# A change to a kernel

A Trainium2 kernel in raw Bass. Each change is traced through the code before it is run; then its result is given, and at the end why.

## The inputs

From the reference program:

~~~python
D_MODEL = 1024
BATCH = 1
SEQ = 512
DEPTH = 2
N_MIXERS = 2
N_CONV = (DEPTH + 1) // 2
N_ATTN = DEPTH // 2
CONV_WIDTH = 31
N_HEADS = 16
HEAD_DIM = D_MODEL // N_HEADS
BLOCK_Q = 128
PEER_HEADS = 8
PEER_DQ = 256
PEER_DQH = PEER_DQ // 2
N_KEYS = 128
N_EXPERTS = N_KEYS * N_KEYS
PEER_TOPK = 16
PEER_CHUNK = 128
ADA_CHUNKS = 6
EPS = 1e-6
kernel_name = 'hybrid_conv_stickbreak_peer_adaln'
_drawn_inputs = setup_inputs
def setup_inputs(seed: int = 0) -> dict:
    key = jax.random.key(seed)
    ks = jax.random.split(key, 24)
    D = D_MODEL
    n = jax.random.normal
    f = jnp.float32
    inv = D ** -0.5
    return {
        'x': n(ks[0], (BATCH, SEQ, D), f),
        'c': n(ks[1], (BATCH, D), f),
        'ada_w': n(ks[2], (DEPTH, D, ADA_CHUNKS * D), f) * (0.5 * inv),
        'ada_b': n(ks[3], (DEPTH, ADA_CHUNKS * D), f) * 0.01,
        'norm_mix_g': 1.0 + 0.02 * n(ks[4], (DEPTH, D), f),
        'norm_ffn_g': 1.0 + 0.02 * n(ks[5], (DEPTH, D), f),
        'cv_w_in': n(ks[6], (N_CONV, D, 2 * D), f) * inv,
        'cv_b_in': n(ks[7], (N_CONV, 2 * D), f) * 0.01,
        'cv_w_dw': n(ks[8], (N_CONV, CONV_WIDTH, D), f) * CONV_WIDTH ** -0.5,
        'cv_b_dw': n(ks[9], (N_CONV, D), f) * 0.01,
        'cv_ln_g': 1.0 + 0.02 * n(ks[10], (N_CONV, D), f),
        'cv_ln_b': n(ks[11], (N_CONV, D), f) * 0.01,
        'cv_w_out': n(ks[12], (N_CONV, D, D), f) * inv,
        'cv_b_out': n(ks[13], (N_CONV, D), f) * 0.01,
        'sb_w_qkv': n(ks[14], (N_ATTN, D, 3 * N_HEADS * HEAD_DIM), f) * inv,
        'sb_w_o': n(ks[15], (N_ATTN, N_HEADS * HEAD_DIM, D), f) * (N_HEADS * HEAD_DIM) ** -0.5,
        'pk_w_q': n(ks[16], (DEPTH, D, PEER_HEADS * PEER_DQ), f) * inv,
        'pk_keys': n(ks[17], (DEPTH, PEER_HEADS, 2, N_KEYS, PEER_DQH), f) * PEER_DQH ** -0.5,
        'pk_u': n(ks[18], (DEPTH, N_EXPERTS, D), f) * inv,
        'pk_v': n(ks[19], (DEPTH, N_EXPERTS, D), f),
        'final_g': 1.0 + 0.02 * n(ks[20], (D,), f),
    }
def setup_inputs(seed=0):
    import zlib
    import numpy as np
    out = dict(_drawn_inputs(seed))
    spreads = {}
    factors = {'norm_mix_g': 2.736,
     'cv_b_in': 4.221,
     'cv_b_dw': 3.205,
     'cv_ln_g': 2.922,
     'cv_ln_b': 4.126,
     'cv_b_out': 3.014,
     'final_g': 2.939}
    for name, (base, spread) in spreads.items():
        noise = np.random.default_rng([zlib.crc32(name.encode()), seed]).standard_normal(out[name].shape)
        drawn = base * np.exp(spread * noise) if base else spread * noise
        out[name] = __import__('jax').numpy.asarray(drawn.astype(out[name].dtype))
    for name, factor in factors.items():
        out[name] = (out[name] * factor).astype(out[name].dtype)
    return out
~~~

## The kernel

This version passes the check below. Parts that the changes do not touch are left out, as marked.

~~~python
from contextlib import ExitStack, contextmanager
import concourse.bass as bass
from concourse import mybir
F32 = mybir.dt.float32
I32 = mybir.dt.int32
U32 = mybir.dt.uint32
ALU = mybir.AluOpType
ACT = mybir.ActivationFunctionType
AX = mybir.AxisListType
P = 128
D = 1024
SEQ = 512
DEPTH = 2
KB = D // P
TILES = SEQ // P
HALF = 2 * P
WIDTH = 31
HEADS = 16
HD = D // HEADS
PAIRS = HEADS // 2
PH = 8
NK = 128
TOPK = 16
PICKS = PH * TOPK
# ... lines 25 to 31 left out
UR = 8
VR = 4
BATCH = 8
BATCHES = PICKS // BATCH
ROUNDS = 2
ROUND = NK // ROUNDS
GROUP = 8
GROUPS = HALF // GROUP
SPARE = 2
# ... lines 41 to 75 left out
class Steps:
    def __init__(self, engine, sem, met):
        self.engine, self.sem, self.met, self.count, self.static = engine, sem, met, 0, 0
    def apart(self):
        self.engine.sem_inc(self.met, 1)
    def __call__(self, instruction):
        instruction.then_inc(self.sem, 1)
        self.count = self.count + 1
        self.static += 1
        self.engine.wait_ge(self.sem, self.count)
    def behind(self, instruction):
        instruction.then_inc(self.sem, 1)
        self.engine.wait_ge(self.sem, self.count)
        self.count = self.count + 1
        self.static += 1
    def free(self, instruction):
        instruction.then_inc(self.sem, 1)
        self.count = self.count + 1
        self.static += 1
    def settle(self):
        self.engine.wait_ge(self.sem, self.count)
# ... lines 97 to 105 left out
def build(nc, a, out):
    with ExitStack() as ctx:
# ... lines 108 to 111 left out
        def sem(name):
            return ctx.enter_context(nc.semaphore(name))
        x = sb("x", [P, TILES, D])
        mod_rows = sb("mod_rows", [P, 3 * D])
        g1_row = mod_rows[:, 0:D]
        g2_row = sb("g2_row", [P, D])
        u_rows = sb("u_rows", [P, UR, D])
        v_rows = sb("v_rows", [P, VR, D])
        weights = sb("weights", [P, 2, CHUNK])
        h_rows = sb("h_rows", [P, 2, D])
        h_t = sb("h_t", [P, KB, HALF])
        scratch = sb("scratch", [P, 3 * D])
        region = sb("region", [P, (SPARE + ROUND) * HALF])
# ... lines 125 to 137 left out
        eps_col = sb("eps_col", [P, 1])
        sumsq = sb("sumsq", [P, 2, 2])
        root = sb("root", [P, 2, 2])
        rstd = sb("rstd", [P, 2, 2])
        iota_keys = sb("iota_keys", [P, NK])
        pick_idx = sb("pick_idx", [P, 2, PICKS])
        pick_gate = sb("pick_gate", [P, 2, 2, PICKS])
        pick_key = sb("pick_key", [P, 2, 2, PICKS])
        idx_now = sb("idx_now", [P, 2, 2, BATCH], I32)
        dots = sb("dots", [P, PICKS])
        acts = sb("acts", [P, PICKS])
# ... lines 149 to 159 left out
        xn = scratch[:, 0:D]
        qs = scratch[:, D:2 * D].rearrange("p (s n) -> p s n", s=2)
        y_tmps = scratch[:, 2 * D:3 * D].rearrange("p (c n) -> p c n", c=2)
        y_tmp = scratch[:, 2 * D + 512:3 * D]
        hot2 = scratch[:, 0:2 * GROUP * NK].rearrange("p (s t n) -> p s t n", s=2, t=GROUP)
        hot1 = scratch[:, 2 * GROUP * NK:2 * GROUP * (NK + ROUND)].rearrange("p (s t n) -> p s t n", s=2, t=GROUP)
        y = mod_rows[:, 0:D]
        pick_t = mod_rows[:, D:D + 3 * HALF].rearrange("p (m t) -> p m t", m=3)
        e_act = mod_rows[:, 2 * D:2 * D + 2 * HALF].rearrange("p (s t) -> p s t", s=2)
        ada_slots = [v_rows[:, i:i + 2, :].rearrange("p r n -> p (r n)") for i in range(0, VR, 2)]
        spare_slots = [region[:, at:at + CHUNK] for at in (0, 2048, 4336, 6384, 12800, 14848)]
        now = ([weights[:, i, :] for i in range(2)] +
               [u_rows[:, i:i + 2, :].rearrange("p r n -> p (r n)") for i in range(0, UR, 2)] + ada_slots)
        sub_keys = u_rows[:, 0:2, :].rearrange("p r n -> p (r n)")
        scores = [u_rows[:, 2:6, :].rearrange("p r n -> p (r n)").rearrange("p (t n) -> p t n", t=2),
                  v_rows[:, 0:4, :].rearrange("p r n -> p (r n)").rearrange("p (t n) -> p t n", t=2)]
        h_w = u_rows[:, 6:8, :].rearrange("p r n -> p (r n)").rearrange("p (k t) -> p k t", k=KB)
        columns_of = [h_t, h_w]
        keys_t = region[:, 0:4096].rearrange("p (k t) -> p k t", k=KB)
        values = region[:, 4096:8192].rearrange("p (t n) -> p t n", t=TILES)
        q_t = region[:, 8192:10240].rearrange("p (k t) -> p k t", k=KB)
        room = [[region[:, 10240 + i * 2048:10240 + (i + 1) * 2048] for i in range(3)],
                [r.rearrange("p r n -> p (r n)") for r in (u_rows[:, 2:4, :], v_rows[:, 0:2, :], u_rows[:, 4:6, :])]]
        beta_of, stay_of = ([r[i].rearrange("p (e t n) -> p e t n", e=2, t=2) for r in room] for i in (0, 2))
        a_t_of = [r[1].rearrange("p (e j q) -> p e j q", e=2, q=HALF) for r in room]
        PAST = WIDTH - 1
        LONG = PAST + SEQ
        u_t = region[:, 0:KB * LONG].rearrange("p (k t) -> p k t", k=KB)
        c_ts = [region[:, 4336 + i * 2048:6384 + i * 2048].rearrange("p (k t) -> p k t", k=KB) for i in range(2)]
# ... lines 189 to 195 stand in the diff
        gates_1 = region[:, 0:ROUND * HALF].rearrange("p (q i r) -> p q i r", i=ROUND, r=QUAD)
        out_e = [ps(f"out_e{i}") for i in range(4)]
        acc = [ps("acc0"), ps("acc1")]
        mid = [ps("mid0"), ps("mid1")]
        turned = [acc[0], acc[1], mid[1]]
# ... lines 201 to 205 left out
        first_banks = [mid, [acc[1], out_e[3]]]
        first_turned = [out_e[2:4], acc]
        mean, var = out_e[1][:, 0:HALF], out_e[2][:, 0:HALF]
# ... lines 209 to 211 left out
        cols_in, b_out_in, final_in, keys_in = map(sem, ("cols_in", "b_out_in", "final_in", "keys_in"))
        x_in = [sem(f"x_in{h}") for h in range(2)]
        consts_ready = sem("consts_ready")
        weights_in = [sem(f"weights_in{i}") for i in range(2)]
        bias_in = sem("bias_in")
        now_in = [sem(f"now_in{i}") for i in range(NOW)]
        now_used = sem("now_used")
        ada_in = [sem(f"ada_in{i}") for i in range(2)]
        late_in = [sem(f"late_in{i}") for i in range(2)]
        late_used = sem("late_used")
        spare_in = [sem(f"spare_in{i}") for i in range(SPARES)]
        acc_full, acc_free, ada_used = sem("acc_full"), sem("acc_free"), sem("ada_used")
        c_silu_ready, c_pad_ready, strips_ready, ada_full, ada_ready, cols_full, rows_full, mod_ready, rows_ready, back_full = map(
            sem, ("c_silu_ready", "c_pad_ready", "strips_ready", "ada_full", "ada_ready", "cols_full", "rows_full", "mod_ready",
                  "rows_ready", "back_full"))
        root_ready, rstd_ready, xn_ready, xn_t_full, h_t_ready, h_rows_ready = map(
            sem, ("root_ready", "rstd_ready", "xn_ready", "xn_t_full", "h_t_ready", "h_rows_ready"))
        conv_ready, mean_full, centred, squared, var_full, dev_ready, normed, silu_ready = map(
            sem, ("conv_ready", "mean_full", "centred", "squared", "var_full", "dev_ready", "normed", "silu_ready"))
        scores_full, scores_ready = map(sem, ("scores_full", "scores_ready"))
        found, looked_up, best_ready, exp_ready, picks_ready = map(
            sem, ("found", "looked_up", "best_ready", "exp_ready", "picks_ready"))
        masked = sem("masked")
        z_full, sigs_ready, a_ready, a_t_full, a_t_ready, o_full, o_ready = map(
            sem, ("z_full", "sigs_ready", "a_ready", "a_t_full", "a_t_ready", "o_full", "o_ready"))
        u_in = [sem(f"u_in{i}") for i in range(UR)]
        v_in = [sem(f"v_in{i}") for i in range(VR)]
        u_used, v_used = sem("u_used"), sem("v_used")
        dots_ready, gelu_ready, acts_ready, x_dense, x_gather = map(
            sem, ("dots_ready", "gelu_ready", "acts_ready", "x_dense", "x_gather"))
        utab_in = [sem(f"utab_in{i}") for i in range(2)]
        vtab_in = [sem(f"vtab_in{i}") for i in range(2)]
        picks_t_full, picks_t_ready, hots_ready, hots_marked, hots_weighed, gates_full, gates_ready = map(
            sem, ("picks_t_full", "picks_t_ready", "hots_ready", "hots_marked", "hots_weighed", "gates_full", "gates_ready"))
        e_dots_full, e_gelu_ready, e_act_ready, vtab_used = map(
            sem, ("e_dots_full", "e_gelu_ready", "e_act_ready", "vtab_used"))
# ... lines 248 to 253 stand in the diff
        def full(stage, l, h, i):
            return NUMBER[stage, l, h, i] + 1
        def free(stage, l, h, i):
            return CREDIT + NUMBER[stage, l, h, i] + 1
        def half_no(l, h):
# ... lines 259 to 261 left out
        def normed_rows(h, which, tt):
            return h_rows[:, tt, :] if which and h else xn
        N_NORMS = 4 * 2 * DEPTH
        PK = {(l, h): half_no(l, h) * 8 for l in range(DEPTH) for h in range(2)}
        quarters = [slice(0, KB // 2), slice(KB // 2, KB)]
# ... lines 267 to 270 left out
        def _(sp):
            sp.dma_start(cols[:, :], a["cols"]).then_inc(cols_in, 16)
            src = {("ada", 0): a["ada0"], ("ada", 1): a["ada1"], ("glu", 0): a["w_in"], ("out", 0): a["w_out"],
                   ("pk", 0): a["pk0"], ("qkv", 1): a["w_qkv"], ("out", 1): a["w_o"], ("pk", 1): a["pk1"]}
            def load(n):
                stage, l, h, i = CHAIN[n]
                if (stage, l, h) == ("qkv", 1, 1) and i in AHEAD:
                    sp.wait_ge(vtab_used, l * NK - 1 + n % 2)
                elif n >= 2:
                    sp.wait_ge(acc_full, n - 1)
                else:
                    sp.wait_ge(now_used, n + 1)
                sp.dma_start(weights[:, n % 2, :], src[stage, l][i, :, :]).then_inc(weights_in[n % 2], 16)
            def load_ada(l, i):
                n = OF_ADA[l, i]
                sp.wait_ge(*((ada_used, n - 1) if n >= 2 else (now_used, NOW)))
                sp.dma_start(ada_slots[n % 2], src["ada", l][i, :, :]).then_inc(ada_in[n % 2], 16)
            def load_late():
                for n in range(LATE):
                    if n < 2:
                        sp.wait_ge(acc_full, AHEAD_AT - 1 + (AHEAD_AT + n) % 2)
                    else:
                        sp.wait_ge(late_used, n - 1)
                    sp.dma_start(weights[:, n % 2, :], a["ada1"][ADA_CHUNKS - LATE + n, :, :]).then_inc(late_in[n % 2], 16)
            def tables(l):
                def u_in_(i, s):
                    sp.dma_start(weights[:, s, 0:D], a["u_t"][bass.ds(i + l * NK, 1), :, :].rearrange("a p n -> p (a n)")
                                 ).then_inc(utab_in[s], 16)
                def v_in_(i, s):
                    sp.dma_start(weights[:, s, D:2 * D], a["pk_v"][bass.ds((i + l * NK) * NK, NK), :]).then_inc(vtab_in[s], 16)
                for s in range(2):
                    if l == 0:
                        sp.wait_ge(late_used, LATE - 1 + s)
                    else:
                        sp.wait_ge(acc_full, len(CHAIN) - 1 + (len(CHAIN) + s) % 2)
                    u_in_(s, s)
                    v_in_(s, s)
                sp.wait_ge(e_dots_full, dense_no(l, 0) + 1)
                u_in_(2, 0)
                def pair(i, more):
                    for s in range(2):
                        n = i * 2 + s + dense_no(l, 0)
                        if s == 0 or more:
                            sp.wait_ge(e_dots_full, n)
# ... lines 315 to 322 stand in the diff
                             ).then_inc(x_in[h], 16)
            for i in range(NOW):
                sp.dma_start(now[i], a["ada0"][i, :, :]).then_inc(now_in[i], 16)
                if i == 1:
                    sp.dma_start(ada_bias[:, :], a["ada_b"][0, :].rearrange("(i n) -> i n", n=NC)).then_inc(bias_in, 16)
                if i == 3:
                    load_x(0)
            for n in range(len(CHAIN)):
# ... lines 331 to 336 left out
                if at == ("glu", 0, 0, 1):
                    sp.dma_start(sub_keys, a["keys0"]).then_inc(keys_in, 16)
                    sp.dma_start(b_out_row, a["b_out"].rearrange("(o n) -> o n", o=1)).then_inc(b_out_in, 16)
                if at == ("glu", 0, 1, 4):
                    sp.wait_ge(ada_full, 2)
                    sp.dma_start(ada_bias[:, :], a["ada_b"][1, :].rearrange("(i n) -> i n", n=NC)).then_inc(bias_in, 16)
                if at[:3] == ("pk", 0, 1) and at[3] < SPARES:
                    sp.dma_start(spare_slots[at[3]], a["ada1"][ADA_CHUNKS - LATE - SPARES + at[3], :, :]).then_inc(spare_in[at[3]], 16)
                if n + 1 == AHEAD_AT:
                    load_late()
                    tables(0)
                if at == ("qkv", 1, 0, QKV[5]):
# ... lines 349 to 358 stand in the diff
        def _(pool):
            steps = Steps(pool, pool_steps, pool_waits_met)
            steps(nc.gpsimd.memset(ident[:, :], 0.0))
            steps(nc.gpsimd.affine_select(out=ident[:, :], in_=ident[:, :], compare_op=ALU.not_equal, fill=1.0,
                                          base=0, pattern=[[-1, P]], channel_multiplier=1))
# ... lines 364 to 371 left out
            steps(nc.gpsimd.memset(ones_mean[:, :], 1.0 / D))
            steps(nc.gpsimd.iota(iota_keys[:, :], pattern=[[1, NK]], base=0, channel_multiplier=0,
                                 allow_small_or_imprecise_dtypes=True))
            nc.gpsimd.memset(eps_col[:, :], EPS).then_inc(consts_ready, 1)
            pool.sem_inc(u_used, U_CREDIT)
            pool.sem_inc(v_used, V_CREDIT)
            def stage_indices(q, b, par, dst):
                steps(nc.gpsimd.tensor_copy(idx_now[:, dst, par, :], pick_idx[:, q % 2, bass.ds(b * BATCH, BATCH)]))
            def u_row(q, b, par, r):
                pool.wait_ge(u_used, (b + q * BATCHES) * BATCH + (r + 1 + U_CREDIT - UR))
                steps.apart()
                nc.gpsimd.indirect_dma_start(u_rows[:, r, :], None, a["pk_u"], bass.IndirectOffsetOnAxis(
# ... lines 384 to 389 left out
            def indices(q, b, par, dst):
                pool.wait_ge(*((u_used, (b + q * BATCHES) * BATCH + (1 + U_CREDIT - BATCH)) if dst == 0 else
# ... lines 392 to 402 left out
            def look_up(l, h, head):
# ... lines 404 to 406 left out
                here = slice(head * TOPK, (head + 1) * TOPK)
                pool.wait_ge(found, number + 1)
                steps(copy(top_f[:, :, :, :], top_i[:, number % 3]))
                for tc in range(4):
                    lists = chosen[:, :, tc * TOPK:(tc + 1) * TOPK]
                    steps.free(tt_op(lists, lists, top_f[:, tc // 2, tc % 2, :].unsqueeze(2).to_broadcast([P, TOPK, TOPK]), ALU.mult))
                steps.settle()
                left = TOPK
                while left > 2:
                    left //= 2
                    steps(tt_op(chosen[:, 0:left], chosen[:, 0:left], chosen[:, left:2 * left], ALU.add))
                steps(tt_op(best_of[:, :, :, :].rearrange("p t c i -> p (t c i)"), chosen[:, 0], chosen[:, 1], ALU.add))
                if h:
                    steps(ts_op(pre_idx[:, :, :], best_of[:, :, 0, :], float(NK), float(l * NK * NK), ALU.mult, ALU.add))
                    last = tt_op(pick_idx[:, :, here], pre_idx[:, :, :], best_of[:, :, 1, :], ALU.add)
# ... lines 422 to 435 left out
            for q in range(2 * DEPTH):
# ... lines 437 to 445 left out
                    indices(q, 0, 0, 0) if q else stage_indices(q, 0, 0, 0)
                    for r in range(BATCH):
                        u_row(q, 0, 0, r)
                with steps.loop(BATCHES // 2 - 1, 4) as i:
                    for par in range(2):
# ... lines 451 to 456 stand in the diff
            pe.sem_inc(scores_ready, CREDIT)
            pe.sem_inc(gates_ready, CREDIT)
            pe.sem_inc(gates_full, CREDIT)
            pe.wait_ge(consts_ready, 1)
            def chunk_in(stage, l, h, i):
# ... lines 462 to 465 left out
            def by_token(stage, l, h, i, lhs, bias=None):
                w, to = chunk_in(stage, l, h, i)
                for tt in range(2):
                    if bias is not None:
                        nc.tensor.matmul(to[:, tt * NC:(tt + 1) * NC], ones_row[0:1, :], bias[0:1, i * NC:(i + 1) * NC],
                                         start=True, stop=False)
                    for k in range(KB):
                        last = nc.tensor.matmul(to[:, tt * NC:(tt + 1) * NC], lhs(k, tt), w[:, k * NC:(k + 1) * NC],
                                                start=k == 0 and bias is None, stop=k == KB - 1)
# ... lines 475 to 496 left out
            def first_turn(tt):
                pe.wait_ge(xn_ready, tt + 1)
                for g in range(2):
                    for j in range(4):
                        k = 4 * g + j
                        last = nc.tensor.transpose(first_turned[tt][g][:, j * P:(j + 1) * P], xn[:, k * P:(k + 1) * P], ident[:, :])
# ... lines 503 to 513 left out
            def beside(stage, l, h, i):
                for layer, n in BESIDE.get((stage, l, h, i), ()):
                    at = OF_ADA[layer, n]
                    pe.wait_ge(ada_in[at % 2], 16 * (at // 2 + 1))
                    ada_chunk(n, ada_slots[at % 2], out_e[1 - layer], n == (0 if layer else NOW)).then_inc(ada_used, 1)
# ... lines 519 to 529 left out
            def spread_rows(l, halves, banks):
                if l and halves[0] == 0:
                    pe.wait_ge(x_dense, 2 * l)
                    pe.wait_ge(x_gather, l)
                for i in halves:
# ... lines 535 to 603 left out
            def first_attention():
# ... lines 605 to 639 left out
                pe.wait_ge(rows_ready, 4 * DEPTH)
# ... lines 641 to 699 left out
            def peer(l):
# ... lines 701 to 711 left out
                def clear(c):
                    nc.tensor.matmul(out_e[c][:, :], zero_row[0:1, :], zero_row[0:1, 0:1].to_broadcast([1, 512]), start=True, stop=False)
# ... lines 714 to 716 left out
                def first_gates(i, s):
# ... lines 718 to 721 left out
                    for t in range(GROUP):
                        first = t if t < GROUP // 2 else t - 1
                        last = nc.tensor.matmul(first_banks[s][t // 4][:, t % 4 * NK:(t % 4 + 1) * NK], hot2[:, s, t, :],
# ... lines 725 to 742 left out
                    last.then_inc(e_dots_full, 1)
                def v_block(pair, s, stop=False):
                    pe.wait_ge(vtab_in[s], pair * 16 + (dense_no(l, 0) // 2 + 1) * 16)
                    pe.wait_ge(e_act_ready, pair * 2 + (dense_no(l, 0) + s + 1))
                    for tt in range(2):
# ... lines 748 to 753 stand in the diff
                    for s in range(2):
                        first_gates(i, s)
                pe.wait_ge(gates_ready, (l * ROUNDS + 1) * GROUPS + CREDIT)
                clear(3)
                with pe.Fori(0, ROUND // 4) as i:
# ... lines 759 to 764 left out
                with pe.Fori((ROUNDS - 1) * ROUND // 2, NK // 2 - 1) as pair:
# ... lines 766 to 768 left out
                u_block(NK // 2 - 1, 1)
                v_block(NK // 2 - 1, 0)
                v_block(NK // 2 - 1, 1, True)
            pe.wait_ge(c_pad_ready, 1)
            for i in range(NOW):
                pe.wait_ge(now_in[i], 16)
                ada_chunk(i, now[i], out_e[0], i == 0).then_inc(now_used, 1)
                if i >= NOW - 2:
                    first_turn(i - (NOW - 2))
            ada_bias_in(0, out_e[0])
# ... lines 779 to 786 left out
            for i in range(8):
                by_channel("glu", 0, 1, i)
                beside("glu", 0, 1, i)
                if i == 1:
                    ada_bias_in(1, out_e[1])
# ... lines 792 to 797 left out
                if i >= 4:
                    spread_rows(0, (i - 4,), [out_e[3], mid[0]])
# ... lines 800 to 815 left out
            for n in range(SPARES):
                pe.wait_ge(spare_in[n], 16)
                ada_chunk(ADA_CHUNKS - LATE - SPARES + n, spare_slots[n], out_e[0], False)
            for n in range(LATE):
                pe.wait_ge(late_in[n % 2], 16 * (n // 2 + 1))
                ada_chunk(ADA_CHUNKS - LATE + n, weights[:, n % 2, :], out_e[0], False).then_inc(late_used, 1)
            ada_bias_in(2, out_e[0])
            spread_columns(2, acc[1])
            peer(0)
            norm(1, 1, 0, lambda: spread_rows(1, range(2), out_e))
            normed_columns(1, 1, 0)
            project(1, 0, 1)
            norm(1, 0, 0, lambda: spread_rows(1, range(2, 4), out_e))
# ... lines 829 to 849 left out
        def _(act):
# ... lines 851 to 854 left out
            def roots(h, t, ready=lambda tt: None):
# ... lines 856 to 858 left out
                nc.scalar.activation(root[:, h, :], sumsq[:, h, :], ACT.Sqrt, scale=1.0 / D, bias=eps_col[:, :]).then_inc(root_ready, 1)
            def scaled(h, which, tt):
                nc.scalar.activation(normed_rows(h, which, tt), x[:, 2 * h + tt, :], ACT.Copy, scale=rstd[:, h, tt:tt + 1]).then_inc(xn_ready, 1)
            def squares(l, h, which):
                if which:
                    act.wait_ge(acc_free, free("out", l, h, 3))
                elif l == 0:
                    act.wait_ge(x_in[h], 16)
                    if h:
                        act.wait_ge(xn_t_full, 4)
                elif h:
                    act.wait_ge(x_gather, l)
                roots(h, 2 * h, (lambda tt: act.wait_ge(x_dense, 2 * l - 1 + tt)) if l and not (which or h) else lambda tt: None)
# ... lines 872 to 887 left out
            def take_quarter(h, which, tt, g, bank):
                for j in range(4):
                    k = 4 * g + j
                    last = nc.scalar.activation(columns_of[h][:, k, tt * P:(tt + 1) * P], bank[:, j * P:(j + 1) * P],
                                                ACT.Identity, scale=mod_cols[:, 2 * which + 1, k:k + 1],
                                                bias=mod_cols[:, 2 * which, k:k + 1])
# ... lines 894 to 900 left out
            def glu(h, i):
# ... lines 902 to 904 left out
                nc.scalar.activation(u_t[:, i, PAST + h * HALF:PAST + (h + 1) * HALF], acc[m % 2][:, 0:HALF], ACT.Identity,
                                     bias=col("b_in", i)).then_inc(acc_free, 1)
            def square_dev(h):
                for n, blocks in enumerate(quarters):
                    act.wait_ge(centred, 2 * h + n + 1)
                    nc.scalar.activation(c_sq[:, blocks, :], c_ts[h][:, blocks, :], ACT.Square).then_inc(squared, 1)
            def deviation(h):
                act.wait_ge(var_full, h + 1)
                nc.scalar.activation(ln_rstd, var, ACT.Sqrt, bias=eps_col[:, :]).then_inc(dev_ready, 1)
            def silu(h):
                for n, blocks in enumerate(quarters):
                    act.wait_ge(normed, 2 * h + n + 1)
                    for k in range(blocks.start, blocks.stop):
                        last = nc.scalar.activation(c_ts[h][:, k, :], c_ts[h][:, k, :], ACT.Silu, scale=col("ln_g", k),
                                                    bias=col("ln_b", k))
                    last.then_inc(silu_ready, 1)
            def take(h, j, kind):
# ... lines 922 to 927 left out
                nc.scalar.activation(to, two, ACT.Copy).then_inc(acc_free, 1)
            def first_attention():
                def sigmoids(pair):
                    for e in range(2):
                        for tt in range(2):
                            n = (tt + 1) * P
                            act.wait_ge(z_full, 4 * pair + 3 + e)
                            for to, sign in ((stay_of, -1), (beta_of, 1)):
                                last = nc.scalar.activation(to[pair % 2][:, e, tt, 0:n], out_e[2 * e][:, tt * P:tt * P + n], ACT.Sigmoid,
                                                            scale=sign * HD ** -0.5)
# ... lines 938 to 946 left out
                def pair_out(pair):
                    act.wait_ge(o_full, pair + 1)
                    nc.scalar.activation(q_t[:, pair, :], mid[pair % 2][:, 0:HALF], ACT.Copy).then_inc(o_ready, 1)
# ... lines 950 to 960 left out
            def second_attention():
                def sigmoids(pair):
                    for e in range(2):
                        for tt in range(2):
                            n = keys_seen(tt)
                            act.wait_ge(z_full, UNITS + 4 * pair + 2 * tt + e + 1)
                            for to, sign in ((stay_of, -1), (beta_of, 1)):
                                last = nc.scalar.activation(to[pair % 2][:, e, tt, 0:n], out_e[2 * e + tt][:, 0:n], ACT.Sigmoid,
                                                            scale=sign * HD ** -0.5)
# ... lines 970 to 978 left out
                def pair_out(pair):
                    act.wait_ge(o_full, PAIRS + pair + 1)
                    nc.scalar.activation(q_t[:, pair, :], mid[0][:, 0:HALF], ACT.Copy).then_inc(o_ready, 1)
# ... lines 982 to 990 left out
            def take_q(l, h, i):
                act.wait_ge(acc_full, full("pk", l, h, i))
                nc.scalar.activation(qs[:, i % 2, :], acc[NUMBER["pk", l, h, i] % 2][:, :], ACT.Copy).then_inc(acc_free, 1)
            def take_scores(l, h, i, bank=None):
                act.wait_ge(scores_full, PK[l, h] + i + 1)
                nc.scalar.activation(scores[h][:, :, i * (2 * NK):(i + 1) * (2 * NK)],
                                     (mid[i % 2] if bank is None else bank)[:, :].rearrange("p (t n) -> p t n", t=2), ACT.Copy
# ... lines 998 to 1009 left out
            def take_back(l, tt):
                act.wait_ge(back_full, 2 * l + tt + 1)
                for c in range(2):
                    last = nc.scalar.activation(h_rows[:, tt, c * 512:(c + 1) * 512], out_e[2 + c][:, :], ACT.Copy)
# ... lines 1014 to 1023 left out
            def peer(l):
                act.wait_ge(picks_t_full, l + 1)
                nc.scalar.activation(pick_t[:, 0:2, :].rearrange("p m t -> p (m t)"), mid[0][:, :], ACT.Copy)
                nc.scalar.activation(pick_t[:, 2, :], mid[1][:, 0:HALF], ACT.Copy).then_inc(picks_t_ready, 1)
                exps(l, 1)
                def take_gates(g, i, s):
                    act.wait_ge(gates_full, i * 2 + ((l * ROUNDS + g) * GROUPS + s + 1 + CREDIT))
                    if g == 0:
                        for c, bank in enumerate(first_banks[s]):
                            last = nc.scalar.activation(
                                gates_0[:, :, bass.ds(i * (2 * GROUP) + s * GROUP + c * (GROUP // 2), GROUP // 2)],
                                bank[:, :].rearrange("p (t i) -> p i t", i=NK)[:, c * ROUND:(c + 1) * ROUND, :], ACT.Copy)
                        last.then_inc(gates_ready, 1)
                    else:
                        act.wait_ge(e_act_ready, i * 4 + (dense_no(l, 0) + 2 * s + 1))
                        nc.scalar.activation(gates_1[:, bass.ds(i * (2 * SPARE) + s * SPARE, SPARE), :, :],
                                             mid[s][:, :].rearrange("p (q r i) -> p q i r", q=SPARE, r=QUAD), ACT.Copy
                                             ).then_inc(gates_ready, 1)
                def weigh_hots(i, s):
                    act.wait_ge(hots_marked, i * 2 + (l * GROUPS + s + 1))
                    for t in range(GROUP // 2, GROUP):
                        last = nc.scalar.activation(hot1[:, s, t, :], hot1[:, s, t, :], ACT.Copy,
                                                    scale=pick_t[:, 2, bass.ds(i * (2 * GROUP) + (s * GROUP + t), 1)])
# ... lines 1047 to 1050 left out
                with act.Fori(0, GROUPS // 2 - 1) as i:
# ... lines 1052 to 1057 left out
                for g in range(ROUNDS):
                    q = 2 * l + g
                    def blocks(b):
                        for n in range(PER_BATCH):
                            act.wait_ge(e_dots_full, b * PER_BATCH + (dense_no(l, g) + n + 1))
                            nc.scalar.activation(e_act[:, n % 2, :], acc[n % 2][:, 0:HALF], ACT.Gelu).then_inc(e_gelu_ready, 1)
                            if g == 0 and n % 2:
                                take_gates(1, b, n // 2)
# ... lines 1066 to 1074 stand in the diff
            squares(0, 0, 0)
            act.wait_ge(rstd_ready, 1)
# ... lines 1077 to 1088 stand in the diff
            for i in range(4, 8):
                glu(0, i)
            for i in range(8):
                if i == 5:
                    square_dev(0)
                if i == 7:
# ... lines 1095 to 1100 left out
                if i >= 4:
                    spread_rows(0, (i - 4,), [out_e[3], mid[0]])
            squares(0, 0, 1)
            norm(0, 0, 1)
            select(0, 0, range(FIRST), {3: lambda: square_dev(1), 4: lambda: (deviation(1), silu(1))})
            squares(0, 1, 1)
            norm(0, 1, 1, lambda: take_q(0, 0, PH - 1), (0, 0, PH - 2), (0, 0, PH - 2, out_e[2]))
# ... lines 1108 to 1112 left out
            squares(1, 1, 0)
            norm(1, 1, 0)
            squares(1, 0, 0)
            spread_rows(1, range(2), out_e)
            norm(1, 0, 0)
            take(1, 0, 1)
            spread_rows(1, range(2, 4), out_e)
# ... lines 1120 to 1123 left out
            squares(1, 0, 1)
# ... lines 1125 to 1127 left out
                take(1, i % 4, i // 4)
            second_attention()
            take_q(1, 0, FIRST)
            take_scores(1, 0, FIRST)
            squares(1, 1, 1)
# ... lines 1133 to 1143 stand in the diff
            tt_op, ts_op = nc.vector.tensor_tensor, nc.vector.tensor_scalar
            stt_op = nc.vector.scalar_tensor_tensor
            dve.wait_ge(consts_ready, 1)
            dve.wait_ge(cols_in, 16)
            def reciprocal_root(l, h, which):
                dve.wait_ge(root_ready, norm_no(l, h, which, 0) // 2 + 1)
                nc.vector.reciprocal(rstd[:, h, :], root[:, h, :]).then_inc(rstd_ready, 1)
            def spread_columns(part):
# ... lines 1152 to 1157 left out
                for to, _, g in norms:
                    last = stt_op(out=mod_cols[:, to + 1, :], in0=mod_cols[:, to + 1, :], scalar=1.0,
                                  in1=col(g, part // 2 * KB, KB), op0=ALU.add, op1=ALU.mult)
                last.then_inc(mod_ready, 1)
            def residual(l, h, i):
# ... lines 1163 to 1165 left out
                at = slice(i * NC, (i + 1) * NC)
                both = y_tmp[:, :].rearrange("p (t n) -> p t n", t=2)
                steps(tt_op(both, acc[m % 2][:, :].rearrange("p (t n) -> p t n", t=2),
                            g1_row[:, at].unsqueeze(1).to_broadcast([P, 2, NC]), ALU.mult))
                to = x[:, 2 * h:2 * h + 2, at]
                tt_op(to, to, both, ALU.add).then_inc(acc_free, 1)
                dve.wait_ge(acc_free, free("out", l, h, i))
            def conv(h, i, taps):
                if taps[0] == 0:
# ... lines 1175 to 1177 left out
                    steps(tt_op(now, now, c_ts[h][:, 2 * i:2 * i + 2, :], ALU.mult))
                for j in taps:
                    for k in (2 * i, 2 * i + 1):
# ... lines 1181 to 1183 left out
                        if j == 0:
                            steps.behind(ts_op(to, seen, tap, col("b_dw", k), ALU.mult, ALU.add))
                        else:
                            steps.behind(stt_op(out=to, in0=seen, scalar=tap, in1=to, op0=ALU.mult, op1=ALU.add))
                steps.settle()
                if taps[-1] == WIDTH - 1:
                    dve.sem_inc(conv_ready, 1)
# ... lines 1191 to 1196 left out
            def normalise(h):
                dve.wait_ge(dev_ready, h + 1)
                steps(nc.vector.reciprocal(ln_rstd, ln_rstd))
                for blocks in quarters:
                    tt_op(c_ts[h][:, blocks, :], c_ts[h][:, blocks, :], ln_rstd.unsqueeze(1).to_broadcast(wide), ALU.mult
                          ).then_inc(normed, 1)
            def attention(h):
                def head_weights(head, par, e):
                    keys = [(2 * h + tt + 1) * P for tt in range(2)]
                    stay, beta = stay_of[par], beta_of[par]
                    for tt, n in enumerate(keys):
# ... lines 1208 to 1211 left out
                        own = slice(n - P, n)
                        steps.behind(tt_op(stay[:, e, tt, own], stay[:, e, tt, own], not_past[:, :], ALU.max))
                        steps.behind(tt_op(beta[:, e, tt, own], beta[:, e, tt, own], keep_past[:, :], ALU.mult))
                    for tt, n in enumerate(keys):
                        steps.behind(nc.vector.tensor_tensor_scan(
                            out=stay[:, e, tt, 0:n][:, ::-1], data0=stay[:, e, tt, 0:n][:, ::-1], data1=stay[:, e, tt, 0:n][:, ::-1],
                            initial=1.0, op0=ALU.mult, op1=ALU.bypass))
                    for tt, n in enumerate(keys):
                        if tt:
                            steps.settle()
                        tt_op(beta[:, e, tt, 0:n - 1], beta[:, e, tt, 0:n - 1], stay[:, e, tt, 1:n], ALU.mult).then_inc(a_ready, 1)
# ... lines 1223 to 1241 left out
            def rank(l, h, head, between=None, marked=False):
# ... lines 1243 to 1262 left out
                for c in range(2):
# ... lines 1264 to 1281 left out
                    if c == mark:
                        dve.sem_inc(found, 1)
# ... lines 1284 to 1293 left out
            def mark_places(l, h, head):
# ... lines 1295 to 1301 left out
                dve.sem_inc(found, 1)
# ... lines 1303 to 1309 left out
            def softmax(l, h):
                for tt in range(2):
# ... lines 1312 to 1315 left out
                    tt_op(gates, gates, gate_inv[:, h, tt, :].unsqueeze(2).to_broadcast([P, PH, TOPK]), ALU.mult
                          ).then_inc(picks_ready, 1)
            def u_dot(q, b, r):
                dve.wait_ge(u_in[r], (b + q * BATCHES) * 16 + 16)
                stt_op(out=u_rows[:, r, :], in0=u_rows[:, r, :], scalar=1.0, in1=h_rows[:, q % 2, :], op0=ALU.mult, op1=ALU.mult,
                       accum_out=dots[:, bass.ds(b * BATCH + r, 1)]).then_inc(u_used, 1)
            def dots_done(q, b):
                dve.wait_ge(u_used, (b + q * BATCHES) * BATCH + (BATCH + U_CREDIT))
                dve.sem_inc(dots_ready, 1)
            def weigh(q, b):
                dve.wait_ge(gelu_ready, b + (q * BATCHES + 1))
                at = bass.ds(b * BATCH, BATCH)
                tt_op(acts[:, at], acts[:, at], pick_gate[:, 1, q % 2, at], ALU.mult).then_inc(acts_ready, 1)
                dve.wait_ge(acts_ready, b + (q * BATCHES + 1))
            def v_add(q, b, r):
# ... lines 1331 to 1333 left out
                stt_op(out=y[:, :], in0=v_rows[:, r % VR, :], scalar=acts[:, bass.ds(b * BATCH + r, 1)], in1=y[:, :],
                       op0=ALU.mult, op1=ALU.add).then_inc(v_used, 1)
            def add_gather(g, c):
                half = slice(c * 512, (c + 1) * 512)
                steps(tt_op(y_tmp[:, :], y[:, half], g2_row[:, half], ALU.mult))
                steps(tt_op(x[:, 2 + g, half], x[:, 2 + g, half], y_tmp[:, :], ALU.add))
            def peer(l):
                dve.wait_ge(picks_t_ready, l + 1)
                def hots(i, s):
# ... lines 1343 to 1345 left out
                    full = [P, GROUP, NK]
# ... lines 1347 to 1350 left out
                    tt_op(hot1[:, s, :, :], hot1[:, s, :, :], pick_t[:, 2, tokens].unsqueeze(2).to_broadcast(wide), ALU.mult
                          ).then_inc(hots_ready, 1)
                def first_hots(i, s):
# ... lines 1354 to 1356 left out
                    wide, full, half = [P, GROUP, ROUND], [P, GROUP, NK], [P, GROUP // 2, ROUND]
# ... lines 1358 to 1363 left out
                    tt_op(mine, mine, pick_t[:, 2, own].unsqueeze(2).to_broadcast(half), ALU.mult).then_inc(hots_ready, 1)
                dve.wait_ge(h_rows_ready, 2 * l + 2)
                pairs = GROUPS // 2 // BATCH
                for r in range(BATCH):
                    with dve.Fori(r * pairs, (r + 1) * pairs) as i:
# ... lines 1369 to 1374 left out
                for g in range(ROUNDS):
# ... lines 1376 to 1378 left out
                    def four(b, after):
                        weigh(q, b)
                        for n in range(PER_BATCH):
                            e_now = e_act[:, n % 2, :]
                            if g == 0:
                                gate = region[:, bass.ds(b * (PER_BATCH * HALF) + (SPARE + n) * HALF, HALF)]
# ... lines 1385 to 1388 left out
                            tt_op(e_now, e_now, gate, ALU.mult).then_inc(e_act_ready, 1)
# ... lines 1390 to 1394 left out
                                v_add(q, b, r)
                        if after:
                            dots_done(*after)
                    with steps.loop(BATCHES - 1, PER_BATCH if g == 0 else 0) as b:
                        four(b, (q, b + 1))
# ... lines 1400 to 1413 stand in the diff
                dve.sem_inc(x_dense, 1)
            dve.wait_ge(c_silu_ready, 1)
            steps(nc.vector.memset(c_pad[:, :, :], 0.0))
            nc.vector.tensor_copy(c_pad[:, :, STRIP - 1:STRIP], c_act[:, :].unsqueeze(2)).then_inc(c_pad_ready, 1)
            nc.vector.tensor_reduce(strips[:, :], ident[:, :].rearrange("p (j m) -> p m j", j=STRIPS), axis=AX.X, op=ALU.add
# ... lines 1419 to 1424 left out
            for k in range(KB):
                last = ts_op(h_t[:, k, P:2 * P], first_turned[1][k // 4][:, k % 4 * P:(k % 4 + 1) * P], mod_cols[:, 1, k:k + 1],
                             mod_cols[:, 0, k:k + 1], ALU.mult, ALU.add)
# ... lines 1428 to 1472 left out
            add_dense(0, 0)
            reciprocal_root(1, 1, 0)
            add_dense(0, 1)
# ... lines 1476 to 1490 left out
            less_best(1, 0)
            for head in range(PH):
                rank(1, 1, head)
                if head == 5:
                    softmax(1, 0)
# ... lines 1496 to 1508 stand in the diff
    from concourse.bass_utils import run_bass_kernel_spmd
    a = {k: np.asarray(v) for k, v in inputs.items()}
    def chunked(w):
        n = w.shape[1]
        return np.ascontiguousarray(w.reshape(KB, P, n // NC, NC).transpose(2, 1, 0, 3)).reshape(n // NC, P, CHUNK)
    def column(v):
        return v.reshape(-1, P).T
    w_in = a["cv_w_in"][0].reshape(D, 2, KB, P).transpose(0, 2, 1, 3).reshape(D, 2 * D)
    arrays = {
        "x": a["x"][0], "w_in": chunked(w_in), "w_out": chunked(a["cv_w_out"][0]),
        "w_qkv": chunked(a["sb_w_qkv"][0]), "w_o": chunked(a["sb_w_o"][0]),
        "b_out": a["cv_b_out"][0], "final_g": a["final_g"], "ada_b": a["ada_b"],
        "pk_u": a["pk_u"].reshape(DEPTH * NK * NK, D), "pk_v": a["pk_v"].reshape(DEPTH * NK * NK, D),
# ... lines 1522 to 1526 left out
    arrays["u_t"] = a["pk_u"].reshape(DEPTH * NK, NK, KB, P).transpose(0, 3, 2, 1).reshape(DEPTH * NK, P, D)
    for l in range(DEPTH):
        arrays[f"ada{l}"] = chunked(a["ada_w"][l])
        arrays[f"pk{l}"] = chunked(a["pk_w_q"][l])
        arrays[f"keys{l}"] = a["pk_keys"][l].transpose(3, 0, 1, 2).reshape(P, PH * 2 * NK)
# ... lines 1532 to 1537 left out
    out = nc.dram_tensor("out", (SEQ, D), F32, kind="ExternalOutput").ap()
    build(nc, aps, out)
    got = run_bass_kernel_spmd(nc, [feeds], core_ids=[0])
    return got.results[0]["out"].reshape(1, SEQ, D)
~~~

## The check

Each version is built for the chip and then run in the instruction-level simulator with its race detector on. The run must end, and the outputs must be finite and agree with the reference within bounds. A version can fail by a data race, a semaphore race, a deadlock, NaN or inf, wrong values, a read of memory that it has not written, or a refusal by the build. The simulator fills memory that was never written with NaN and refuses most reads of bytes that still belong to an earlier tile.

## Change 1, to the kernel above

~~~diff
--- before.py
+++ after.py
@@ -189,7 +189,7 @@
         ln_rstd = region[:, 8432:8688]
         b_out_row = region[0:1, 8704:9728]
         c_sq = region[:, 12800:14848].rearrange("p (k t) -> p k t", k=KB)
-        final_row = region[:, 0:1024]
+        final_row, first_scaled = h_rows[:, 0, :], u_rows[:, 0, :]
         rank_room = [region[:, 10240:12288], u_rows[:, 2:4, :].rearrange("p r n -> p (r n)")]
         chosen_of = [r[:, 1024:].rearrange("p (k n) -> p k n", k=TOPK) for r in rank_room]
         gates_0 = region[:, SPARE * HALF:].rearrange("p (i t) -> p i t", t=HALF)
@@ -248,6 +248,8 @@
         act_steps, dve_steps, pool_steps = sem("act_steps"), sem("dve_steps"), sem("pool_steps")
         pool_waits_met, dve_waits_met = sem("pool_waits_met"), sem("dve_waits_met")
         last_root_ready, out_ready, stored = sem("last_root_ready"), sem("out_ready"), sem("stored")
+        x_first, rstd_first, scaled_first, out_first, v_half, x_shared, y_copied = map(
+            sem, ("x_first", "rstd_first", "scaled_first", "out_first", "v_half", "x_shared", "y_copied"))
         LAST = (2, 3, 0, 1)
         CREDIT = 2
         U_CREDIT, V_CREDIT = BATCH, BATCH
@@ -315,8 +317,16 @@
                             u_in_(i * 2 + (s + 1), 1 - s)
                         sp.wait_ge(vtab_used, n - 1)
                         v_in_(i * 2 + s, s)
-                with sp.Fori(1, NK // 2 - 1) as i:
-                    pair(i, True)
+                if l < DEPTH - 1:
+                    with sp.Fori(1, NK // 2 - 1) as i:
+                        pair(i, True)
+                else:
+                    with sp.Fori(1, NK // 2 - NK // 8) as i:
+                        pair(i, True)
+                    sp.wait_ge(u_used, (2 * l + 1) * PICKS + U_CREDIT)
+                    sp.dma_start(final_row, a["final_g"].partition_broadcast(P)).then_inc(final_in, 16)
+                    with sp.Fori(NK // 2 - NK // 8, NK // 2 - 1) as i:
+                        pair(i, True)
                 pair(NK // 2 - 1, False)
             def load_x(h):
                 sp.dma_start(x[:, 2 * h:2 * h + 2, :], a["x"][h * HALF:(h + 1) * HALF, :].rearrange("(t p) d -> p t d", p=P)
@@ -349,10 +359,11 @@
                     sp.wait_ge(u_used, 2 * PICKS + U_CREDIT)
                     sp.dma_start(sub_keys, a["keys1"]).then_inc(keys_in, 16)
             tables(1)
-            sp.wait_ge(e_act_ready, DEPTH * NK)
-            sp.dma_start(final_row, a["final_g"].partition_broadcast(P)).then_inc(final_in, 16)
             for n, t in enumerate(LAST):
-                sp.wait_ge(out_ready, n + 1)
+                if n:
+                    sp.wait_ge(out_ready, n)
+                else:
+                    sp.wait_ge(out_first, 1)
                 sp.dma_start(out[t * P:(t + 1) * P, :], x[:, t, :]).then_inc(stored, 16)
             sp.wait_ge(stored, 16 * TILES)
         @block.gpsimd
@@ -451,6 +462,13 @@
                         both(q, i * 2 + par, par, (q, i * 2 + (par + 1)))
                 both(q, BATCHES - 2, 0, (q, BATCHES - 1))
                 both(q, BATCHES - 1, 1, (q + 1, 0) if q % 2 == 0 else None)
+            pool.wait_ge(final_in, 16)
+            pool.wait_ge(scaled_first, 1)
+            nc.gpsimd.tensor_tensor(x[:, LAST[0], :], first_scaled, final_row, ALU.mult).then_inc(out_first, 1)
+            pool.wait_ge(y_copied, 1)
+            half = slice(512, D)
+            steps(nc.gpsimd.tensor_tensor(qs[:, 0, :], qs[:, 0, :], g2_row[:, half], ALU.mult))
+            nc.gpsimd.tensor_tensor(x[:, 1, half], x[:, 1, half], qs[:, 0, :], ALU.add).then_inc(x_shared, 1)
         @block.tensor
         def _(pe):
             pe.sem_inc(acc_free, CREDIT)
@@ -748,6 +766,8 @@
                         for c in range(2):
                             last = nc.tensor.matmul(out_e[2 * tt + c][:, :], e_act[:, s, tt * P:(tt + 1) * P],
                                                     weights[:, s, D + c * 512:D + (c + 1) * 512], start=False, stop=stop)
+                        if stop and not tt:
+                            last.then_inc(v_half, 1)
                     last.then_inc(vtab_used, 1)
                 u_block(0, 0)
                 with pe.Fori(0, GROUPS // 2) as i:
@@ -1066,9 +1086,17 @@
                     with act.Fori(0, BATCHES - 1) as b:
                         blocks(b)
                         row_gelu(q, b + 1)
+                    if l == DEPTH - 1 and g:
+                        act.wait_ge(x_first, 1)
+                        square_last(LAST[0])
                     blocks(BATCHES - 1)
                     if g == 0:
                         row_gelu(q + 1, 0)
+            def square_last(t):
+                steps(nc.scalar.activation(xn[:, :], x[:, t, :], ACT.Square, accum_out=sumsq[:, t // 2, t % 2:t % 2 + 1]))
+            def root_last(t):
+                nc.scalar.activation(root[:, t // 2, t % 2:t % 2 + 1], sumsq[:, t // 2, t % 2:t % 2 + 1], ACT.Sqrt, scale=1.0 / D,
+                                     bias=eps_col[:, :]).then_inc(last_root_ready, 1)
             def ada(part):
                 act.wait_ge(ada_full, part + 1)
                 nc.scalar.activation(ada_rows[:, :], out_e[part % 2][:, 0:NC], ACT.Copy).then_inc(ada_ready, 1)
@@ -1077,12 +1105,12 @@
             scaled(0, 0, 0)
             act.wait_ge(xn_t_full, 2)
             scaled(0, 0, 1)
-            squares(0, 1, 0)
             ada(0)
             act.wait_ge(mod_ready, 1)
             for g in range(2):
                 last = take_quarter(0, 0, 0, g, first_turned[0][g])
             last.then_inc(h_t_ready, 1)
+            squares(0, 1, 0)
             for i in range(4):
                 glu(0, i)
             norm(0, 1, 0)
@@ -1133,11 +1161,18 @@
             norm(1, 1, 1, None, (1, 0, PH - 1), (1, 0, PH - 1, out_e[0]))
             select(1, 1, between={2: lambda: take_back(1, 0), 3: lambda: exps(1, 0), 4: lambda: take_back(1, 1)})
             peer(1)
-            for t in LAST:
+            root_last(LAST[0])
+            act.wait_ge(u_used, 2 * DEPTH * PICKS + U_CREDIT)
+            act.wait_ge(rstd_first, 1)
+            nc.scalar.activation(first_scaled, x[:, LAST[0], :], ACT.Copy, scale=rstd[:, 1, 0:1]).then_inc(scaled_first, 1)
+            act.wait_ge(vtab_used, DEPTH * NK)
+            nc.scalar.activation(qs[:, 0, :], out_e[3][:, :], ACT.Copy).then_inc(y_copied, 1)
+            for t in LAST[1:]:
                 act.wait_ge(*((x_gather, DEPTH) if t >= 2 else (x_dense, 2 * DEPTH - 1 + t)))
-                steps(nc.scalar.activation(xn[:, :], x[:, t, :], ACT.Square, accum_out=sumsq[:, t // 2, t % 2:t % 2 + 1]))
-                nc.scalar.activation(root[:, t // 2, t % 2:t % 2 + 1], sumsq[:, t // 2, t % 2:t % 2 + 1], ACT.Sqrt, scale=1.0 / D,
-                                     bias=eps_col[:, :]).then_inc(last_root_ready, 1)
+                if t == 1:
+                    act.wait_ge(x_shared, 1)
+                square_last(t)
+                root_last(t)
         @block.vector
         def _(dve):
             steps = Steps(dve, dve_steps, dve_waits_met)
@@ -1400,14 +1435,31 @@
                     four(BATCHES - 1, (q + 1, 0) if g == 0 else None)
                     dve.wait_ge(v_used, (q + 1) * PICKS + V_CREDIT)
                     dve.wait_ge(gates_full, (l + 1) * ROUNDS * GROUPS + CREDIT)
+                    if l == DEPTH - 1 and g:
+                        first_root()
                     for c in range(2):
                         add_gather(g, c)
+                    if l == DEPTH - 1 and not g:
+                        dve.sem_inc(x_first, 1)
                 dve.sem_inc(x_gather, 1)
-            def add_dense(l, tt):
-                dve.wait_ge(vtab_used, (l + 1) * NK)
-                for c in range(2):
+            def first_root():
+                dve.wait_ge(last_root_ready, 1)
+                nc.vector.reciprocal(rstd[:, 1, 0:1], root[:, 1, 0:1]).then_inc(rstd_first, 1)
+            def scale_last(n, t):
+                dve.wait_ge(last_root_ready, n + 1)
+                steps(nc.vector.reciprocal(rstd[:, t // 2, t % 2:t % 2 + 1], root[:, t // 2, t % 2:t % 2 + 1]))
+                stt_op(out=x[:, t, :], in0=x[:, t, :], scalar=rstd[:, t // 2, t % 2:t % 2 + 1], in1=final_row, op0=ALU.mult,
+                       op1=ALU.mult).then_inc(out_ready, 1)
+            def add_dense(l, tt, halves=range(2)):
+                if tt:
+                    dve.wait_ge(vtab_used, (l + 1) * NK)
+                else:
+                    dve.wait_ge(v_half, l + 1)
+                for c in halves:
                     steps.behind(tt_op(y_tmps[:, c, :], out_e[2 * tt + c][:, :], g2_row[:, c * 512:(c + 1) * 512], ALU.mult))
-                for c in range(2):
+                if len(halves) == 1:
+                    steps.settle()
+                for c in halves:
                     half = slice(c * 512, (c + 1) * 512)
                     steps.behind(tt_op(x[:, tt, half], x[:, tt, half], y_tmps[:, c, :], ALU.add))
                 steps.settle()
@@ -1496,13 +1548,10 @@
             less_best(1, 1)
             peer(1)
             add_dense(1, 0)
-            add_dense(1, 1)
+            add_dense(1, 1, range(1))
             dve.wait_ge(final_in, 16)
-            for n, t in enumerate(LAST):
-                dve.wait_ge(last_root_ready, n + 1)
-                steps(nc.vector.reciprocal(rstd[:, t // 2, t % 2:t % 2 + 1], root[:, t // 2, t % 2:t % 2 + 1]))
-                stt_op(out=x[:, t, :], in0=x[:, t, :], scalar=rstd[:, t // 2, t % 2:t % 2 + 1], in1=final_row, op0=ALU.mult,
-                       op1=ALU.mult).then_inc(out_ready, 1)
+            for n, t in enumerate(LAST[1:]):
+                scale_last(n + 1, t)
 def kernel(**inputs):
     import numpy as np
     import concourse.bacc as bacc
~~~

### Trace

1. Hunks in order.
- `final_row` moves from `region[:, 0:1024]` to `h_rows[:, 0, :]`; `first_scaled` is `u_rows[:, 0, :]`.
- Seven new semaphores.
- SP `tables(1)` is split at pair 48, with a wait on `u_used` and the `final_row` load between.
- The SP tail drops the `e_act_ready` wait; the first store waits on `out_first`.
- Pool gets three `tensor_tensor` on `x[:, 2]`, `qs[:, 0]` and `x[:, 1, 512:]`.
- PE adds `v_half` after the tt=0 half of the last `v_block`.
- ACT squares tile 2 inside `peer(1)`, moves `squares(0, 1, 0)` later, and gets a new tail copying `out_e[3]`.
- DVE: `x_first`, `first_root`, `scale_last`, and `add_dense` by halves.

2. SP split. `NK // 2 - NK // 8` is 64 - 16 = 48, so the trips are 1..47 and 48..62, then `pair(63, False)`. The total is as before. The wait is `(2*1+1)*128 + 8` = 392. Pool's credit gives 8 and each `u_dot` gives 1, so 392 means q = 0, 1, 2 are done. Could SP starve DVE here? Round 0 of layer 1 covers blocks 0..63, and pairs up to 47 load blocks past 90. The q=2 dots therefore need no table that SP still holds back. No cycle.

3. Is `h_rows[:, 0, :]` free at 392? `u_dot` reads `h_rows[:, q % 2, :]`: slot 0 for q=2, slot 1 for q=3. The writer `take_back(1, 0)` comes before those dots. The load overwrites a slot whose last printed reader has counted. The readers of `final_row` (Pool, DVE) both wait on `final_in` at 16, the single load's full increment.

4. `first_scaled` in `u_rows[:, 0, :]`. ACT waits `2 * DEPTH * PICKS + U_CREDIT` = 520, which is 512 dots plus 8, so every gathered row has been consumed and each dot's own write into `u_rows` has finished. For q=3 Pool calls `both(..., None)` last, so no further gather lands there. Free.

5. Tile 2 on DVE and ACT. `add_gather(0, c)` writes `x[:, 2]` with `steps(...)`, which waits for completion, so `dve.sem_inc(x_first, 1)` truly follows the data. ACT waits for it before `square_last(2)`, which writes `xn`, scratch columns 0..1023. Those bytes belong to `hot2`; could PE still be reading them? DVE waits `gates_full` at `(1+1)*2*32+2` = 130 before `add_gather(0)`, hence before `x_first`. ACT takes the second gates in round 0 at `if g == 0 and n % 2`, 16*2 = 32 calls, so that value is reached in round 0. PE has read all hots by then.

6. Does the new ACT/DVE exchange cycle? ACT finishes `blocks(15)` on `e_dots_full` alone, then runs `root_last(2)`, raising `last_root_ready` to 1. DVE's `first_root` waits for 1 after `four(15)`, which needs only that gelu. ACT next waits for `u_used` at 520 (step 4) and then for `rstd_first`, which DVE gives straight after. DVE then runs `add_gather(1)` and raises `x_gather`, which ACT needs only for t=3. `square_last` waits through `steps` before the Sqrt reads `sumsq[:, 1, 0]`; the Sqrt writes `root[:, 1, 0]` alone, and t=3 later writes `root[:, 1, 1]`. The closures are defined below `peer` but before its call. The chain is linear.

7. Pool tile 2: `x[:, 2] = first_scaled * final_row`, after `final_in` and `scaled_first`. ACT's scaled read of `x[:, 2]` is complete at `scaled_first`, its square was stepped earlier, and DVE's last write was before `x_first`. SP stores tile 2 after `out_first`. All operands are fp32, and all are in SBUF, as GpSimd requires, since it cannot touch PSUM according to the Trainium skill, "PSUM — Partial Sum Buffer".

8. `v_half`. `if stop and not tt` sits inside the tt loop after the c loop, so it fires once per layer on the matmul into `out_e[1]`. The Trainium skill, "TensorE: Matmul & The Clock Gate", states that matmuls complete in program order, so `out_e[0]` is done as well. DVE then reads banks `out_e[0]` and `out_e[1]` while PE writes `out_e[2]` and `out_e[3]`: different banks, no collision. Values are 1 for l=0 and 2 for l=1, matching `l + 1`.

9. Who relied on `vtab_used` before the first `x_dense`? `add_dense(0, 0)` writes only `y_tmps` and `x[:, 0]`. `PE spread_rows(1, ...)` waits for `x_dense` at 2, which still follows `vtab_used` through `add_dense(0, 1)`. ACT's `x_dense` wait at 1 leads to `xn` and `sumsq`, which PE's last `v_block` does not read; it reads `e_act` in `mod_rows` and `weights`. Nothing printed is exposed.

10. `add_dense` with one half. `behind` waits for everything before its own instruction, so with two halves the first add is issued after the first multiply finished, and the second after the second. With one half, the add would be issued while its own multiply is pending; `if len(halves) == 1: steps.settle()` covers exactly that.

11. The shared tile 1. ACT waits `vtab_used` at 256 (no credit on it), then copies `out_e[3]` to `qs[:, 0, :]`, scratch 1024..1535, 512 columns. DVE's half uses `out_e[2]` and scratch 2048..2559: other bank, other bytes. `xn` ends at 1023. Pool waits for `y_copied`, multiplies by `g2_row[:, 512:]` with `steps` (waited), then adds into `x[:, 1, 512:]`; DVE adds into `x[:, 1, 0:512]`. ACT squares t=1 only after `x_dense` at 4 and `x_shared`. DVE's final scale follows ACT's `last_root_ready`, so Pool's write is ordered transitively.

12. Tail counts. `scale_last(n + 1, t)` waits for `last_root_ready` 2, 3, 4 for tiles 3, 0, 1, the order of `root_last`. `out_ready` reaches 1, 2, 3 and SP waits for 1, 2, 3 after `out_first`. `stored` reaches 64.

13. The moved `squares(0, 1, 0)`. ACT now waits for `ada_full`, `mod_ready` and reads `first_turned[0]` before producing the half-1 root. `take_quarter` for tt=0 needs PE's first turn, covered by `xn_t_full` at 2 above. Could DVE demand the half-1 root before it gives `mod_ready`? That would be a cycle. The DVE lines between `strips` and the `h_t` loop are left out, so their order is not visible; the printed lines show no such wait ahead of `mod_ready`. `norm(0, 1, 0)` still comes after `squares(0, 1, 0)`, and `root_ready` increments keep their order. `xn` is overwritten only after `xn_t_full` at 4, as that function still waits.

14. Weighing. The riskiest new accesses are the early `final_row` load into `h_rows`, closed by the `u_used` wait at 392, and ACT's early write of `xn`, closed by `gates_full` ahead of `x_first`. The residual risk is a deadlock through the unprinted DVE order around `mod_ready`. No printed line leads to a failure, so a pass is the forecast.

Verdict before the run: it passes the check (chance of passing: 79 in 100).

### Result

The version passed the check. It also gave the right result on a Trainium2 chip.

## Why change 1 passed

A near version was refused by the build:

~~~text
ValueError: I-3143 (InstTensorTensor): ins[0], tensor 'out_e3', is in PSUM, which the Pool engine (nc.gpsimd) cannot read or write, and the compiler refuses it. Issue this instruction on nc.vector or nc.scalar, or give it a tensor in SBUF
  line 1584, in kernel: build(nc, aps, out)
  line 369, in build: @block.gpsimd
  line 470, in _: steps(nc.gpsimd.tensor_tensor(qs[:, 0, :], out_e[3][:, :], g2_row[:, half], ALU.mult))
~~~

From that version to this one:

~~~diff
--- before.py
+++ after.py
@@ -249,6 +249,6 @@
         pool_waits_met, dve_waits_met = sem("pool_waits_met"), sem("dve_waits_met")
         last_root_ready, out_ready, stored = sem("last_root_ready"), sem("out_ready"), sem("stored")
-        x_first, rstd_first, scaled_first, out_first, v_half, x_shared = map(
-            sem, ("x_first", "rstd_first", "scaled_first", "out_first", "v_half", "x_shared"))
+        x_first, rstd_first, scaled_first, out_first, v_half, x_shared, y_copied = map(
+            sem, ("x_first", "rstd_first", "scaled_first", "out_first", "v_half", "x_shared", "y_copied"))
         LAST = (2, 3, 0, 1)
         CREDIT = 2
@@ -466,7 +466,7 @@
             pool.wait_ge(scaled_first, 1)
             nc.gpsimd.tensor_tensor(x[:, LAST[0], :], first_scaled, final_row, ALU.mult).then_inc(out_first, 1)
-            pool.wait_ge(vtab_used, DEPTH * NK)
+            pool.wait_ge(y_copied, 1)
             half = slice(512, D)
-            steps(nc.gpsimd.tensor_tensor(qs[:, 0, :], out_e[3][:, :], g2_row[:, half], ALU.mult))
+            steps(nc.gpsimd.tensor_tensor(qs[:, 0, :], qs[:, 0, :], g2_row[:, half], ALU.mult))
             nc.gpsimd.tensor_tensor(x[:, 1, half], x[:, 1, half], qs[:, 0, :], ALU.add).then_inc(x_shared, 1)
         @block.tensor
@@ -1166,4 +1166,6 @@
             act.wait_ge(rstd_first, 1)
             nc.scalar.activation(first_scaled, x[:, LAST[0], :], ACT.Copy, scale=rstd[:, 1, 0:1]).then_inc(scaled_first, 1)
+            act.wait_ge(vtab_used, DEPTH * NK)
+            nc.scalar.activation(qs[:, 0, :], out_e[3][:, :], ACT.Copy).then_inc(y_copied, 1)
             for t in LAST[1:]:
                 act.wait_ge(*((x_gather, DEPTH) if t >= 2 else (x_dense, 2 * DEPTH - 1 + t)))
@@ -1456,4 +1458,6 @@
                 for c in halves:
                     steps.behind(tt_op(y_tmps[:, c, :], out_e[2 * tt + c][:, :], g2_row[:, c * 512:(c + 1) * 512], ALU.mult))
+                if len(halves) == 1:
+                    steps.settle()
                 for c in halves:
                     half = slice(c * 512, (c + 1) * 512)
~~~

The place most easily broken is the second half of tile 1, which the change moves off the Vector engine. The product starts in PSUM bank `out_e[3]`, and Pool cannot reach PSUM; the message says so ("which the Pool engine (nc.gpsimd) cannot read or write"), and the skill page on PSUM states the same rule. The near version gave Pool `out_e[3][:, :]` as an input and the build refused it.

Here ACT, which may read PSUM, waits `act.wait_ge(vtab_used, DEPTH * NK)` and copies the bank into `qs[:, 0, :]` in SBUF, raising `y_copied`. Pool waits for `y_copied`, multiplies `qs[:, 0, :]` by `g2_row[:, half]` in place, and adds into `x[:, 1, half]`. ACT squares tile 1 only after `x_shared`.

The near version's diff also adds `if len(halves) == 1: steps.settle()`. With one half, `behind` waits for the count before its own multiply, so the add could be issued while `y_tmps[:, 0, :]` is still being written. The skill page on the Vector engine says its drain does not make a same-engine read-after-write safe. The build refused the near version before any run, so what the missing settle would have done there is not run.

The trace in hindsight. Step 11 decided it with the copy through `qs`, and step 10 with the settle; step 7 had stated that GpSimd cannot touch PSUM. Step 2 holds: 392 is three sets of 128 dots plus 8, the q=2 dots belong to round 0 with its blocks 0 to 63, and pairs to 47 cover those blocks. Step 6 says too much in "which needs only that gelu": the printed `four` also calls `weigh`, which waits for `gelu_ready`, and a `v_used` wait stands before `first_root`. ACT calls `row_gelu(q, b + 1)` for the last batch before `blocks(BATCHES - 1)`, so its conclusion of no cycle stands. Step 13 rested on left-out Vector lines around `mod_ready`; the pass settles that doubt for this version in the simulator, and the chip run gave the right result.

To carry over. When work on a matmul result is moved to Pool, check that each operand is in SBUF and that the copying engine's semaphore precedes Pool's read; when a two-pass loop using `behind` shrinks to one trip, check what now separates the write from the read.
